# A change to a kernel

A Trainium2 kernel in raw Bass. Each change is traced through the code before it is run; then its result is given, and at the end why.

## The inputs

From the reference program:

~~~python
D_MODEL = 1024
BATCH = 1
SEQ = 1024
DEPTH = 2
CTX_LEN = 256
GRID_W = 64
N_MIXERS = 3
ROPE_BASE = 10000.0
EPS = 1e-6
BLOCK = 128
A_HEADS = 16
A_KV_HEADS = 4
A_GROUP = A_HEADS // A_KV_HEADS
A_HEAD_DIM = D_MODEL // A_HEADS
A_WIDTH = A_HEADS * A_HEAD_DIM
A_KV_WIDTH = A_KV_HEADS * A_HEAD_DIM
A_IN = 2 * A_WIDTH + 2 * A_KV_WIDTH
WINDOW = 128
B_HEADS = 16
B_NOPE = 64
B_ROPE = 32
B_V = 64
B_Q_LORA = D_MODEL // 2
B_KV_LORA = D_MODEL // 4
B_WIDTH = B_HEADS * B_V
B_IN = B_Q_LORA + B_KV_LORA + B_ROPE + B_WIDTH
C_INNER = 2 * D_MODEL
C_HEAD_DIM = 64
C_HEADS = C_INNER // C_HEAD_DIM
C_GROUPS = 4
C_HPG = C_HEADS // C_GROUPS
C_STATE = 128
C_CONV_K = 3
C_CHUNK = 128
C_CONV_DIM = C_INNER + 2 * C_GROUPS * C_STATE
C_IN = C_INNER + C_CONV_DIM + 2 * C_HEADS
DT_MIN = 1e-3
DT_MAX = 1e-1
F32 = jnp.float32
PLE_DIM = 256
RET_HEADS = 4
RET_HEAD_DIM = 128
SB_HEADS = 4
SB_HEAD_DIM = 128
RET_WIDTH = RET_HEADS * RET_HEAD_DIM
SB_WIDTH = SB_HEADS * SB_HEAD_DIM
def setup_inputs(seed=0):
    out = dict(first_inputs(seed))
    for name, value in second_inputs(seed + 1).items():
        if name != "x":
            out[name + "_2"] = value
    return out
def setup_inputs(seed=0):
    import zlib
    import numpy as np
    out = dict(_drawn_inputs(seed))
    spreads = {}
    factors = {'ctx': 3.677,
     'ada_b': 6.358,
     'norm_g': 8.0,
     'a_sink': 8.0,
     'b_q_norm': 8.0,
     'b_w_uq': 3.401,
     'b_kv_norm': 8.0,
     'rwkv_w1_2': 21.515,
     'rwkv_w2_2': 8.0,
     'rwkv_a0_2': 4.103,
     'rwkv_a1_2': 3.935,
     'rwkv_a2_2': 3.957,
     'rwkv_lnx_bias_2': 8.0}
    for name, (base, spread) in spreads.items():
        noise = np.random.default_rng([zlib.crc32(name.encode()), seed]).standard_normal(out[name].shape)
        drawn = base * np.exp(spread * noise) if base else spread * noise
        out[name] = __import__('jax').numpy.asarray(drawn.astype(out[name].dtype))
    for name, factor in factors.items():
        out[name] = (out[name] * factor).astype(out[name].dtype)
    return out
~~~

## The kernel

This version passes the check below. Parts that the changes do not touch are left out, as marked.

~~~python
import math
from contextlib import ExitStack, contextmanager
import numpy as np
import concourse.bass as bass
from concourse import mybir
from concourse.alu_op_type import AluOpType as ALU
F32 = mybir.dt.float32
ACT = mybir.ActivationFunctionType
AX = mybir.AxisListType
P = 128
D = 1024
KD = D // P
CTX_TILES, X_TILES = 2, 8
ALL_TILES = CTX_TILES + X_TILES
BANK = 512
# ... lines 16 to 24 left out
W_HEADS, W_DIM, W_CHUNK = 16, 64, 64
# ... lines 26 to 29 left out
    row = np.repeat(np.arange(n // 64), 64).astype(np.float32)
# ... lines 31 to 56 left out
    scale = f(R_DIM ** -0.5)
# ... lines 58 to 72 left out
def fan(columns, n):
    p, k = columns.shape
    return columns.unsqueeze(2).broadcast_to([p, k, n])
# ... lines 76 to 79 left out
def stage(nc):
    with nc.cleanup_on_exit():
        yield
    nc.all_engine_barrier()
# ... lines 84 to 89 left out
    def __init__(self, eng, sem, per, i=0, before=0):
        self.eng, self.sem, self.per, self.round, self.base, self.n = eng, sem, per, i, i * per + before, 0
        self.signalled = None
    def did(self, instruction, signal=None):
# ... lines 94 to 103 left out
class Weights:
    def __init__(self, nc, mem, name, sources, room=None):
        self.sources = sources
        self.at = {n: mem.enter_context(nc.sbuf_tensor(f"{name}_{n}", shape, F32)) for n, (shape, _) in sources.items()} if room is None else room
        self.arrived = {n: nc.alloc_semaphore(f"{name}_{n}_in") for n in sources}
    def load(self, sp, names=None):
        for n in self.sources if names is None else names:
            shape, source = self.sources[n]
            sp.dma_start(self.at[n][:, :, :] if len(shape) == 3 else self.at[n][:, :, :, :], source).then_inc(self.arrived[n], 16)
class Columns:
    def __init__(self, nc, name, at, sources):
        self.at, self.sources = at, sources
        self.arrived = [nc.alloc_semaphore(f"{name}_in{slot}") for slot in range(2)]
    def load(self, sp, i):
        sp.dma_start(self.at[i % 2], self.sources[i]).then_inc(self.arrived[i % 2], 16)
# ... lines 119 to 123 left out
    def __init__(self, nc, mem, name, core, x, bank, gain, shift, rows, final=None):
        sem = lambda n: nc.alloc_semaphore(f"{name}_{n}")
        self.core, self.x, self.bank, self.gain, self.shift, self.final = core, x, bank, gain, shift, final
        self.squares, self.xn = rows
        self.stat = mem.enter_context(nc.sbuf_tensor(f"{name}_stat", [P, 2], F32))
        self.stat_steps, self.normed, self.xn_made, self.xT_made, self.steps, self.constants_in = (
            sem(n) for n in ("stat_steps", "normed", "xn_made", "xT_made", "steps", "constants_in"))
        self.norms = 1 if final is None else 2
# ... lines 132 to 164 left out
    def __init__(self, nc, mem, name, core, gain, shift, psum, one_row=False, hT=None):
        self.gain, self.shift, self.psum = gain, shift, psum
        self.ident, self.eps = core.ident, core.eps
# ... lines 168 to 171 left out
        self.stat = mem.enter_context(nc.sbuf_tensor(f"{name}_stat", [P, 2], F32))
        self.stat_steps = nc.alloc_semaphore(f"{name}_stat_steps")
        self.xn_made = nc.alloc_semaphore(f"{name}_xn_made")
        self.xT_made = nc.alloc_semaphore(f"{name}_xT_made")
# ... lines 176 to 213 left out
    def __init__(self, nc, mem):
        self.x = mem.enter_context(nc.sbuf_tensor("x_rows", [P, ALL_TILES, D], F32))
        self.ident = mem.enter_context(nc.sbuf_tensor("ident", [P, P], F32))[:, :]
        self.eps = mem.enter_context(nc.sbuf_tensor("eps", [P, 1], F32))
        self.psum = mem.enter_context(nc.psum_tensor("psum", [P, 8 * BANK], F32))
        self.gain = mem.enter_context(nc.sbuf_tensor("modulated_gain", [P, 2, 2, KD], F32))
        self.shift = mem.enter_context(nc.sbuf_tensor("modulated_shift", [P, 2, 2, KD], F32))
        self.silu = mem.enter_context(nc.sbuf_tensor("cond_silu", [P, 2, KD], F32))
        self.pick = mem.enter_context(nc.sbuf_tensor("pick_rows", [P, 2], F32))
        self.hT = mem.enter_context(nc.sbuf_tensor("columns", [P, KD, P], F32))[:, :, :]
    def banks(self, first, n=1):
        return self.psum[:, first * BANK:(first + n) * BANK]
# ... lines 226 to 235 left out
        last = pe.matmul(bank[thin_rows(k % THIN), 0:n], left[:, :, k], right[:, k, :], start=(k < THIN), stop=(k + THIN >= KD))
# ... lines 237 to 241 left out
        sb = lambda name, shape: mem.enter_context(nc.sbuf_tensor(name, shape, F32))
        cond, sig = sb("cond", [P, 2, KD]), sb("cond_sigmoid", [P, 2, KD])
        bias, rows, norm = sb("ada_bias", [2, 2 * D]), sb("ada_rows", [P, 2 * D]), sb("ada_norm", [P, KD])
        slots = sb("ada_slots", [P, BLOCKS, KD, BANK])
        xn, squares, stat = sb("ada_xn", [P, D]), sb("ada_squares", [P, D]), sb("ada_stat", [P, 2])
# ... lines 247 to 252 left out
        col_bank, xT_banks = core.banks(4), core.banks(6, 2)
# ... lines 254 to 276 left out
            def _(act):
                one_table(act)
                act.wait_ge(cond_in, 32)
                act.activation(sig[:, :, :], cond[:, :, :], ACT.Exp, scale=-1.0).then_inc(exp_made, 1)
                act.wait_ge(x0_in, 16)
                act.activation(squares[:, :], core.x[:, 0, :], ACT.Square, accum_out=stat[:, 0:1]).then_inc(stat_steps, 1)
                act.wait_ge(stat_steps, 1)
                act.wait_ge(eps_made, 1)
                act.activation(stat[:, 1:2], stat[:, 0:1], ACT.Ln, scale=1.0 / D, bias=core.eps[:, :]).then_inc(stat_steps, 1)
                act.wait_ge(stat_steps, 2)
                act.activation(stat[:, 1:2], stat[:, 1:2], ACT.Exp, scale=-0.5).then_inc(stat_steps, 1)
# ... lines 288 to 347 left out
    CHUNKS = [(0, c) for c in range(8, 12)] + [(1, c) for c in range(12)]
    def __init__(self, nc, mem, core, a, rows_out):
        sb = lambda n, shape: mem.enter_context(nc.sbuf_tensor(f"later_{n}", shape, F32))
        sem = lambda n: nc.alloc_semaphore(f"later_{n}")
        self.core, self.a, self.rows_out = core, a, rows_out
        self.slots, self.bias = sb("slots", [P, 2, KD, self.WIDTH]), sb("bias", [2, 2, self.WIDTH])
        self.rows, self.sums, self.norm = sb("rows", [P, 2, self.WIDTH]), sb("sums", [2, 2, self.WIDTH]), sb("norm", [P, KD])
        self.slot_in = [sem(f"slot_in{k}") for k in range(2)]
        self.norm_in, self.zeroed, self.used, self.rows_made, self.turned, self.sums_made, self.modulated = (
            sem(n) for n in ("norm_in", "zeroed", "used", "rows_made", "turned", "sums_made", "modulated"))
        self.stored = [sem(f"stored{k}") for k in range(2)]
        self.bank, self.col_bank = core.banks(0), core.banks(1)
# ... lines 360 to 366 left out
        layer, c = self.CHUNKS[n]
# ... lines 368 to 377 left out
        layer, c = self.CHUNKS[n]
# ... lines 379 to 392 left out
        rows = self.rows[:, n % 2, :]
# ... lines 394 to 419 left out
        core, part = self.core, 2 * KD
# ... lines 421 to 427 left out
    dve, heads = steps.eng, u.shape[1]
# ... lines 429 to 439 left out
    NT, H, KV = ALL_TILES, A_HEADS, A_KV * A_DIM
    with ExitStack() as mem:
        sb = lambda n, shape: mem.enter_context(nc.sbuf_tensor(f"{name}_{n}", shape, F32))
        w_kv, table = sb("w_kv", [P, KD, 2 * KV]), sb("table", [P, NT, 2, A_DIM])
        xn, squares, stat = sb("xn", [P, D]), sb("squares", [P, D]), sb("stat", [P, 2])
# ... lines 445 to 452 left out
        xT_banks, q_bank, kv_bank = core.banks(0, 2), [core.banks(2), core.banks(3)], core.banks(4)
# ... lines 454 to 594 left out
    H, PAIRS = A_HEADS, WINDOW_PAIRS
# ... lines 596 to 601 left out
        sb = lambda n, shape: mem.enter_context(nc.sbuf_tensor(f"{name}_{n}", shape, F32))
# ... lines 603 to 621 left out
            def _(sp):
                prefetch(sp)
# ... lines 624 to 774 left out
def gate_and_project(nc, core, name, o, o_from, tiles, weights, late, columns, gate_rows, next_tile, next_gain, next_shift, following, later=None, final=None):
    with ExitStack() as mem:
        sb = lambda n, shape: mem.enter_context(nc.sbuf_tensor(f"{name}_{n}", shape, F32))
        wg0, wg1, wo = (weights.at[n] for n in ("wg0", "wg1", "wo"))
# ... lines 779 to 782 left out
        gate_in, g_made, silu_made, og_made, ogT_made, ogT_read, y_made, y_steps = (
            nc.alloc_semaphore(f"{name}_{n}") for n in (
                "gate_in", "g_made", "silu_made", "og_made", "ogT_made", "ogT_read", "y_made", "y_steps"))
# ... lines 786 to 791 left out
        scratch = [sb("squares", [P, D])[:, :], sb("next_xn", [P, D])[:, :]] if later is None else [row_of(later.slots[:, n, 0:D // later.WIDTH, :]) for n in range(2)]
# ... lines 793 to 795 left out
        ahead = Ahead(nc, mem, f"{name}_next", core, core.x[:, next_tile, :], core.banks(0, 2), next_gain, next_shift, scratch,
                      None if final is None else final_gain[:, :])
# ... lines 798 to 800 left out
        CHUNKS = 0 if later is None else len(later.CHUNKS)
# ... lines 802 to 957 left out
    H, PAIRS = B_HEADS, B_HEADS // 2
# ... lines 959 to 987 left out
        sb = lambda n, shape: mem.enter_context(nc.sbuf_tensor(f"{name}_{n}", shape, F32))
        w = sb("w", [P, KD, LATENTS - B_QL])
        w_q, w_qr, w_k, w_v = sb("w_q", [P, QB, H, B_NOPE]), sb("w_qr", [P, QB, H, B_ROPE]), sb("w_k", [P, VB, H, B_NOPE]), sb("w_v", [P, VB, H, B_V])
        table, gain = sb("table", [P, ALL_TILES, 2, B_ROPE]), sb("latent_gain", [P, QB + VB])
        xn, squares, stat = sb("xn", [P, D]), sb("squares", [P, D]), sb("stat", [P, 2])
# ... lines 993 to 1004 left out
        xT_banks, cq_bank, ckv_bank, cT_banks = core.banks(0, 2), core.banks(2), core.banks(3), core.banks(4, 2)
# ... lines 1006 to 1363 left out
                def load(p):
                    slot = p % 2
                    done = pair_in[slot]
                    both = lambda t: t[2 * p:2 * p + 2].rearrange("h d t -> (h d) t")
                    sp.dma_start(qT[:, slot, :], both(q_dram)).then_inc(done, 16)
                    sp.dma_start(kT[:, slot, :], both(k_dram)).then_inc(done, 16)
                    for h in range(2):
                        for i in range(2):
                            rows = slice(unit(h, i) * B_ROPE, (unit(h, i) + 1) * B_ROPE)
                            sp.dma_start(qr[rows, slot, :], qr_dram[2 * p + h]).then_inc(done, 16)
                    sp.dma_start(v[:, slot, :, :], values_of[:, :, 2 * p * B_V:(2 * p + 2) * B_V]).then_inc(done, 16)
# ... lines 1375 to 1541 left out
def retention(nc, core, a, weights, next_weights, o, hT_dram):
# ... lines 1543 to 1545 left out
    with ExitStack() as mem:
# ... lines 1547 to 1559 left out
        (norm_in, first_in, tables_in, qk_made, z_made, v_moved, silu_made, qk_steps, qT_made, qT_moved, s_made, sT_made, out_made, kv_made, state_made, n_steps,
         rstd_made, g_steps) = (nc.alloc_semaphore(f"{name}_{n}") for n in (
# ... lines 1562 to 1734 left out
def stick_projections(nc, core, a, weights, hT_dram, o, qT, kT, v):
# ... lines 1736 to 1739 left out
    with ExitStack() as mem:
        hT = mem.enter_context(nc.sbuf_tensor(f"{name}_hT", [P, KD, CHUNK * P], F32))
# ... lines 1742 to 1750 left out
            def _(sp):
                def load(t):
                    sp.dma_start(hT[:, :, columns(t)], hT_dram[t]).then_inc(hT_in[t % CHUNK], 16)
                for t in range(CHUNK):
                    load(t)
                sp.wait_ge(turned_made, len(turns) // 2)
                for t in range(CHUNK, LAST):
                    sp.wait_ge(zg_made, order.index(t - CHUNK) + 1)
                    load(t)
            @block.scalar
            def _(act):
                for n, t in enumerate(order):
                    act.wait_ge(zv_made, n + 1)
                    act.activation(v[:, t, :], v_banks[n % 2], ACT.Copy).then_inc(v_moved, 1)
                    act.wait_ge(zg_made, n + 1)
                    act.activation(o[:, t, W:], g_banks[n % 2], ACT.Silu).then_inc(g_moved, 1)
            @block.vector
            def _(dve):
                for n, (c, h, which) in enumerate(turns):
                    if n == len(turns) // 2:
                        dve.wait_ge(zg_made, order.index(CHUNK - 1) + 1)
                        dve.tensor_copy(hT[:, :, columns(LAST)], core.hT).then_inc(hT_in[LAST % CHUNK], 16)
                    dve.wait_ge(turned_made, n + 1)
                    dst = (qT, kT)[which]
                    dve.tensor_copy(dst[:, h, c * CHUNK * P:(c + 1) * CHUNK * P], turned_banks[n % 4]).then_inc(turned_moved, 1)
# ... lines 1776 to 1810 left out
def stick_breaking(nc, core, a, o, qT, kT, v, room, prefetch):
# ... lines 1812 to 1819 left out
    with ExitStack() as mem:
# ... lines 1821 to 1824 left out
        (mask_in, z_made, soft_steps, relu_made, summed, arg_made, w_made, turned, moved, pv_done, o_read) = (
            nc.alloc_semaphore(f"{name}_{n}") for n in (
# ... lines 1827 to 1835 left out
        with nc.Block() as block:
            @block.sync
            def _(sp):
                sp.dma_start(mask[:, :], a["stick_mask"]).then_inc(mask_in, 16)
                prefetch(sp)
# ... lines 1841 to 1899 left out
            def _(pe):
# ... lines 1901 to 1932 left out
                for u in range(len(units)):
                    if u + 2 <= LAST:
                        scores(u + 2)
                    turn(u)
# ... lines 1937 to 1943 stand in the diff
        sb = lambda n, shape: mem.enter_context(nc.sbuf_tensor(f"{name}_{n}", shape, F32))
        wo0, wo1, wg0, wg1, wp = (weights.at[n] for n in ("wo0", "wo1", "wg0", "wg1", "wp"))
# ... lines 1946 to 1961 stand in the diff
        with nc.Block() as block:
            @block.sync
# ... lines 1964 to 1975 stand in the diff
                if final is not None:
                    sp.dma_start(gain[:, :], final[0].partition_broadcast(P)).then_inc(gain_in, 16)
                    with sp.Fori(0, X_TILES) as i:
# ... lines 1979 to 1989 stand in the diff
                    act.activation(oT[:, :, :], blocks(oT_banks), ACT.Copy).then_inc(oT_moved, 1)
                def gate(i):
                    act.wait_ge(pp_made, i)
                    act.activation(pT[:, :, :], blocks(pT_all[:, i, :], PD), ACT.Copy).then_inc(pT_copied, 1)
                    act.wait_ge(g_made, i + 1)
                    act.wait_ge(steps_sem, i * STEPS)
                    act.activation(sig[:, :], g_banks, ACT.Sigmoid).then_inc(sig_made, 1)
# ... lines 1997 to 2000 left out
                def move_xT(i):
                    act.wait_ge(xT_made, i + 1)
                    act.wait_ge(g_made, i)
                    act.activation(xT[:, :, :], blocks(xT_banks), ACT.Copy).then_inc(xT_moved, 1)
                def norm(i):
                    act.wait_ge(steps_sem, (i + 1) * STEPS)
                    act.wait_ge(normed, i)
                    act.activation(squares[:, :], x(i), ACT.Square, accum_out=stat[:, 0:1]).then_inc(stat_steps, 1)
                    act.wait_ge(stat_steps, i * 3 + 1)
                    act.activation(stat[:, 1:2], stat[:, 0:1], ACT.Ln, scale=1.0 / D, bias=core.eps[:, :]).then_inc(stat_steps, 1)
# ... lines 2011 to 2028 stand in the diff
                act.wait_ge(p_moved, X_TILES // PB)
# ... lines 2030 to 2037 stand in the diff
                if final is not None:
                    norm(X_TILES - 3)
# ... lines 2040 to 2048 left out
            def _(dve):
# ... lines 2050 to 2060 left out
                def norm(i):
                    dve.wait_ge(stat_steps, i * 3 + 3)
                    dve.scalar_tensor_tensor(x(i), x(i), stat[:, 1:2], gain[:, :], ALU.mult, ALU.mult).then_inc(normed, 1)
                def tile(i, behind):
                    if behind:
# ... lines 2066 to 2071 stand in the diff
                    dve.wait_ge(gain_in, 16)
# ... lines 2073 to 2078 left out
                if final is not None:
                    norm(X_TILES - 2)
                gate(X_TILES - 1)
                if final is not None:
# ... lines 2083 to 2094 stand in the diff
                    product(pe, y_banks[:, 0:BANK], oT[:, :, :], wo0[:, :, :])
                    product(pe, y_banks[:, BANK:], oT[:, :, :], wo1[:, :, :], y_made)
                def transpose_x(i):
# ... lines 2098 to 2105 stand in the diff
                    product(pe, g_banks[:, 0:BANK], xT[:, :, :], wg0[:, :, :])
# ... lines 2107 to 2134 stand in the diff
                gate(X_TILES - 2)
                transpose_x(X_TILES - 1)
                gate(X_TILES - 1)
def rwkv_projections(nc, core, a, raw, first):
# ... lines 2139 to 2141 left out
    R, K, V, G, W, A = range(STREAMS)
    ORDER = (W, A, K, R, V, G)
    OUTPUTS = (K, A, R, W, V, G)
    with ExitStack() as mem:
# ... lines 2146 to 2154 left out
        small_in, mu_in, lora_in, mix_made, diff_steps, mul_made, down_made, down_moved, out_made, moved, stored_even, stored_odd, ones_made = (
            nc.alloc_semaphore(f"{name}_{n}") for n in (
# ... lines 2157 to 2159 left out
        stored = (stored_even, stored_odd)
# ... lines 2161 to 2163 left out
        with nc.Block() as block:
# ... lines 2165 to 2248 left out
            def _(pe):
# ... lines 2250 to 2278 left out
                def tile(i, ahead):
# ... lines 2280 to 2286 left out
                    if ahead:
                        front.pe_transpose(pe, i + 1)
                    first_product(i, 5)
# ... lines 2290 to 2296 stand in the diff
    LEVELS, GROUPS, GH = 5, 4, W_HEADS // 4
    QUADS, ITEMS = W_HEADS // 4, 8
    UNITS = LEVELS * GROUPS
# ... lines 2300 to 2311 stand in the diff
        T, TT = inv[:, 0, :, :], inv[:, 1, :, :]
# ... lines 2313 to 2320 stand in the diff
        chunk = lambda c: slice(c * C, (c + 1) * C)
        SIGNALS = ("keys_in", "params_in", "ones_made", "r_in", "sw_in", "g_in", "stored", "L_made", "L_moved", "before_made", "own_decay", "kk_made", "less_one", "key_steps",
                   "kk_squared", "ss_steps", "ln_made", "rnorm_made", "bonus_rows", "bonus_made", "x_ready", "y_started", "t_made", "t_moved",
# ... lines 2324 to 2368 left out
        with nc.Block() as block:
            @block.sync
            def _(sp):
# ... lines 2372 to 2397 left out
                for i in range(NT):
                    if i + 1 < NT:
                        sp.wait_ge(q["LC_made"], i + 1)
                        sp.wait_ge(q["own_decay"], i + 1)
                        load_decays(i + 1)
                        if i:
                            sp.wait_ge(q["s_prod"], i * CHUNKS)
# ... lines 2405 to 2410 stand in the diff
                            sp.wait_ge(q["y_started"], 2 * i - 1)
                            load_values(i + 1)
# ... lines 2413 to 2421 stand in the diff
                pool.wait_ge(q["keys_in"], KEY_CONSTS * 16)
                pool.wait_ge(q["params_in"], CONSTS * 16)
                def start_output(i):
                    pool.wait_ge(v_in[i % 2], 16 * (i // 2 + 1))
                    pool.wait_ge(q["bonus_made"], i + 1)
# ... lines 2427 to 2431 left out
                def finish_output(i):
# ... lines 2433 to 2442 left out
                for i in range(NT):
# ... lines 2444 to 2450 left out
                        scale_rows(pool, i + 1)
# ... lines 2452 to 2458 stand in the diff
                copy = lambda out, in_: act.activation(out, in_, ACT.Copy)
                def decays(i):
                    act.wait_ge(q["L_made"], i + 1)
                    if i:
                        act.wait_ge(q["t_made"], (i - 1) * ITEMS + 6)
# ... lines 2464 to 2485 left out
                def means(i):
                    act.wait_ge(q["summed"], i + 1)
                    act.activation(mean[:, :], mean[:, :], ACT.Copy, scale=1.0 / N).then_inc(q["mean_made"], 1)
                def square_deviations(i):
                    act.wait_ge(q["dev_made"], i + 1)
                    act.activation(squares[:, :], dev[:, :], ACT.Square).then_inc(q["dev_squared"], 1)
                def norm_heads(i):
                    act.wait_ge(q["var_made"], i + 1)
                    act.activation(var[:, :], var[:, :], ACT.Ln, scale=1.0 / N, bias=ln_eps[:, :]).then_inc(q["act_steps"], 1)
                    act.wait_ge(q["act_steps"], i + 1)
                    act.activation(var[:, :], var[:, :], ACT.Exp, scale=-0.5).then_inc(q["rstd_made"], 1)
# ... lines 2497 to 2520 left out
                for i in range(NT):
# ... lines 2522 to 2536 left out
                    act.wait_ge(q["hm_made"], i + 1)
                    copy(HmT[:, :, :, :], core.banks(2, 2).rearrange("p (c n t) -> p c n t", c=CHUNKS, n=PAIRS)).then_inc(q["hm_moved"], 1)
                    act.wait_ge(q["tg_made"], i + 1)
# ... lines 2540 to 2548 stand in the diff
                for_heads = lambda t, n: t.unsqueeze(1).broadcast_to([P, n, C])
                grp = lambda t, m: t[:, (m % GROUPS) * GH:(m % GROUPS + 1) * GH, :]
                def sums(i):
                    dve.wait_ge(q["kk_squared"], i + 1)
                    dve.tensor_reduce(norm[:, :], heads(e0[i % 2]), AX.X, ALU.add).then_inc(q["ss_steps"], 1)
# ... lines 2554 to 2558 left out
                def variances(i):
                    dve.wait_ge(q["dev_squared"], i + 1)
                    dve.tensor_reduce(var[:, :], heads(squares), AX.X, ALU.add).then_inc(q["var_made"], 1)
                def deviations(i):
                    dve.wait_ge(q["y_prod"], i + 1)
                    Y = apart(core.banks(6, 2))
                    dve.tensor_reduce(mean[:, :].rearrange("p (n e) -> p n e", e=2), Y, AX.X, ALU.add).then_inc(q["summed"], 1)
                    if i + 1 < NT:
                        mask_quad(i + 1, 1)
                    dve.wait_ge(q["mean_made"], i + 1)
                    if i:
                        dve.wait_ge(q["y_steps"], (i - 1) * Y_STEPS + 3)
                    tt(pairs(heads(dev)), Y, pairs(fan(mean[:, :], N)), ALU.subtract).then_inc(q["dev_made"], 1)
# ... lines 2572 to 2595 left out
                def join(i, m):
                    dve.wait_ge(q["join_made"], i * UNITS + (m + 1))
                    first = 0 if m < UNITS - GROUPS else 1
                    part = inv[:, first:, (m % GROUPS) * GH:(m % GROUPS + 1) * GH, :].rearrange("p u h t -> p u (h t)")
                    tt(part, part, core.banks(4 + m % 4).rearrange("p (u c) -> p u c", u=2)[:, first:, :], ALU.subtract).then_inc(q["joined"], 1)
                def state(i, c):
                    rows = chunk(c)
# ... lines 2603 to 2608 stand in the diff
                    dve.wait_ge(q["eC_made"], i + 1)
                    tt(S[:, :, :], S[:, :, :], fan(eC[:, i % 2, :, c], N), ALU.mult).then_inc(q["s_moved"], 1)
                def first_rows():
                    dve.wait_ge(q["rnorm_made"], 1)
                    tt(heads(kk), heads(kk), fan(norm[:, :], N), ALU.mult).then_inc(q["key_steps"], 1)
# ... lines 2614 to 2640 left out
                for i in range(NT):
# ... lines 2642 to 2654 left out
                    for c in range(CHUNKS):
# ... lines 2656 to 2666 stand in the diff
                head = lambda h: slice(h * N, (h + 1) * N)
                split = lambda h: slice((h % 2) * BANK + (h // 2) * N, (h % 2) * BANK + (h // 2 + 1) * N)
# ... lines 2669 to 2786 left out
                def to_state(i, c):
                    rows = chunk(c)
                    pe.wait_ge(q["u_moved"], i * CHUNKS + (c + 1))
                    for h in range(H):
                        out = core.banks(2)[at(h), (h // 2) * N:(h // 2 + 1) * N]
                        pe.matmul(out, b[i % 2][rows, head(h)], U[rows, h, :], start=True, stop=False)
                        last = pe.matmul(out, k[i % 2][rows, head(h)], v[i % 2][rows, head(h)], start=False, stop=True)
# ... lines 2794 to 2799 stand in the diff
                                last = pe.matmul(core.banks(6, 2)[chunk(c), split(h)], A[chunk(c), 1 + i % 2, h, u, :], right[chunk(c), h, :],
                                                 start=False, stop=True, skip_group_check=True)
                    last.then_inc(q["y_prod"], 1)
# ... lines 2803 to 2812 left out
                for i in range(NT):
                    inverse(i)
                    weigh(i)
                    ahead = i + 1 < NT
# ... lines 2817 to 2820 left out
                    for n in range(3, 6):
                        turn_rows(i + 1, n) if ahead else None
                    from_state(i, 1)
                    if ahead:
# ... lines 2825 to 2832 stand in the diff
                        for n in range(1, QUADS):
# ... lines 2834 to 2836 left out
def program(nc, a, out):
    with ExitStack() as mem:
        core = Core(nc, mem)
        rows = nc.dram_tensor("modulation_rows", [2, 2, 3 * D], F32, kind="Internal").ap()
# ... lines 2841 to 2845 left out
        room = rooms.enter_context(nc.sbuf_tensor("first_weights", [P, KD, BANK], F32))
        both = ExitStack()
        mem.enter_context(both)
        hT = [core.hT, both.enter_context(nc.sbuf_tensor("other_columns", [P, KD, P], F32))[:, :, :]]
        cq_in = nc.alloc_semaphore("latent_w_cq_in")
        with ExitStack() as layer:
# ... lines 2852 to 2855 left out
            first = Weights(nc, layer, "window_first", {"wg0": halves("wg", a["a_w_in"][0][:, D + 2 * A_KV * A_DIM:])["wg0"]}, room={"wg0": room})
# ... lines 2857 to 2871 left out
            with ExitStack() as held:
# ... lines 2873 to 2875 left out
                def following(sp):
# ... lines 2877 to 2887 left out
        row = lambda t: t.rearrange("p k n -> p (k n)")
# ... lines 2889 to 2896 left out
        with ExitStack() as layer:
            o = layer.enter_context(nc.sbuf_tensor("latent_o", [P, X_TILES, D], F32))
            gate_halves = halves("wg", a["b_w_in"][0][:, B_LATENTS:])
            first = Weights(nc, layer, "latent_first", {"wg0": gate_halves["wg0"]}, room={"wg0": room})
# ... lines 2901 to 2913 left out
        even.at.update({f"w{n}": rooms.enter_context(nc.sbuf_tensor(f"room{n}", [P, KD, width], F32)) for n in range(1, 4)})
        weights, room = even, even.at
        with ExitStack() as layer:
            o = layer.enter_context(nc.sbuf_tensor("even_o", [P, X_TILES, D], F32))
            with ExitStack() as held:
# ... lines 2919 to 2923 left out
                output_sources = lambda layer, w_out: {**halves("wo", w_out), **halves("wg", a["ple_gate_2"][layer]),
# ... lines 2925 to 2927 left out
                first = Weights(nc, held, "rwkv_first", {**halves("r", a["odd_w_in_2"][0, 0]), **halves("k", a["odd_w_in_2"][0, 1])},
                                room=rooms_of({"k0": 2, "k1": 3, "r0": 0, "r1": 1}))
                with ExitStack() as heads:
# ... lines 2931 to 2934 left out
                    with stage(nc):
                        stick_breaking(nc, core, a, o, qT, kT, v, [room[f"w{n}"] for n in range(2)], lambda sp: weights.load(sp, ("wo0", "wo1")))
# ... lines 2937 to 2955 stand in the diff
        "rwkv_w2_2", "rwkv_a0_2", "rwkv_a1_2", "rwkv_a2_2", "rwkv_k_k_2", "rwkv_k_a_2", "rwkv_r_k_2", "rwkv_lnx_gain_2",
# ... lines 2957 to 2973 left out
~~~

## The check

Each version is built for the chip and then run in the instruction-level simulator with its race detector on. The run must end, and the outputs must be finite and agree with the reference within bounds. A version can fail by a data race, a semaphore race, a deadlock, NaN or inf, wrong values, a read of memory that it has not written, or a refusal by the build. The simulator fills memory that was never written with NaN and refuses most reads of bytes that still belong to an earlier tile. The race detector takes semaphore waits and drains, with what follows from them, as order. Queue order serves between TensorE's matmuls and transposes, except in the row-tile case below; on another engine it does not order a compute instruction's write after an earlier compute instruction's read, whatever the distance. It also counts as data races, when nothing orders them, two engines on one PSUM bank and 32-partition quadrant, reads included; two matmuls from different row tiles of one tiling mode into one bank and quadrant; and two Pool instructions in which different Q7 cores both read or both write the same 16 partitions, the cores being counted from each operand's start partition. A wait on an engine's compute instruction covers its earlier compute instructions. Most reads of SBUF or PSUM bytes last written under another tensor's name are refused, padding included.

## Change 1, to the kernel above

~~~diff
--- before.py
+++ after.py
@@ -1937,7 +1937,7 @@
                     if u:
                         outputs(u - 1)
                 outputs(LAST)
-def project_and_gate(nc, core, a, name, layer, o, weights, rows=None, final=None, following=None):
+def project_and_gate(nc, core, a, name, layer, heads, rest, weights, rows=None, heads_in=None, last=None, final=None, following=None):
     PD = 2
     PB = BANK // (PD * P)
     with ExitStack() as mem:
@@ -1946,16 +1946,16 @@
         p_rows, pT_all, pT = sb("p_rows", [P, X_TILES, PD * P]), sb("pT_all", [P, X_TILES, PD * P]), sb("pT", [P, PD, P])
         oT, xT, sig, add = sb("oT", [P, KD, P]), sb("xT", [P, KD, P]), sb("sig", [P, D]), sb("add", [P, D])
         o_row, x_row = sb("o_row", [P, D]), sb("x_row", [P, D])
-        (p_in, o_first_in, o_rest_in, o_copied, x_copied, oT_made, oT_moved, y_made, x_summed, xT_made, xT_moved, g_made, sig_made,
+        (p_in, o_rest_in, o_copied, x_copied, oT_made, oT_moved, y_made, x_summed, xT_made, xT_moved, g_made, sig_made,
          p_transposed, p_moved, pT_copied, pp_made, steps_sem) = (
             nc.alloc_semaphore(f"{name}_{n}") for n in (
-                "p_in", "o_first_in", "o_rest_in", "o_copied", "x_copied", "oT_made", "oT_moved", "y_made", "x_summed", "xT_made", "xT_moved",
+                "p_in", "o_rest_in", "o_copied", "x_copied", "oT_made", "oT_moved", "y_made", "x_summed", "xT_made", "xT_moved",
                 "g_made", "sig_made", "p_transposed", "p_moved", "pT_copied", "pp_made", "steps"))
         x = lambda i: core.x[:, i + CTX_TILES, :]
         oT_banks, y_banks, xT_banks, g_banks = (core.banks(n, 2) for n in (0, 2, 4, 6))
         pp_banks = core.banks(4, 2)
         if final is not None:
-            gain, stat, squares = sb("gain", [P, D]), sb("stat", [P, 2]), sb("squares", [P, D])
+            gain, stat, squares = sb("gain", [P, D]), sb("stat", [P, 2]), last.squares
             gain_in, stat_steps, normed, stored = (nc.alloc_semaphore(f"{name}_{n}") for n in ("gain_in", "stat_steps", "normed", "stored"))
         blocks = lambda t, n=KD: t.rearrange("p (k t) -> p k t", k=n)
         STEPS = 2
@@ -1964,12 +1964,11 @@
             def _(sp):
                 if rows is not None:
                     row_tiles = rows.rearrange("(t p) d -> p t d", p=P)
-                    sp.dma_start(o[:, 0:2, :], row_tiles[:, 0:2, :]).then_inc(o_first_in, 16)
-                    weights.load(sp, ("wo0", "wo1"))
+                    sp.dma_start(rest[:, 0, :], row_tiles[:, 2, :]).then_inc(o_rest_in, 16)
                 sp.dma_start(p_rows[:, :, :], a["p_2"][layer, 0].rearrange("(t p) d -> p t d", p=P)).then_inc(p_in, 16)
                 weights.load(sp, ("wg0", "wg1", "wp"))
                 if rows is not None:
-                    sp.dma_start(o[:, 2:, :], row_tiles[:, 2:, :]).then_inc(o_rest_in, 16)
+                    sp.dma_start(rest[:, 1:X_TILES - 3, :], row_tiles[:, 3:X_TILES - 1, :]).then_inc(o_rest_in, 16)
                 if following is not None:
                     sp.wait_ge(y_made, X_TILES)
                     following(sp)
@@ -1979,11 +1978,15 @@
                         hold(sp, normed, i + 1)
                         sp.dma_start(final[1][bass.ds(i * P, P), :], x(i)).then_inc(stored, 16)
                     sp.wait_ge(stored, X_TILES * 16)
+            @block.gpsimd
+            def _(pool):
+                if last is not None:
+                    last.pool_finish(pool, rest[:, X_TILES - 3, :])
             @block.scalar
             def _(act):
-                def copy_o(i):
-                    act.wait_ge(oT_made, i)
-                    act.activation(o_row[:, :], o[:, i, :], ACT.Copy).then_inc(o_copied, 1)
+                def copy_rest(i):
+                    act.wait_ge(oT_made, i + 2)
+                    act.activation(o_row[:, :], rest[:, i, :], ACT.Copy).then_inc(o_copied, 1)
                 def move_oT(i):
                     act.wait_ge(oT_made, i + 1)
                     act.wait_ge(y_made, i)
@@ -2011,18 +2014,19 @@
                     act.wait_ge(stat_steps, i * 3 + 2)
                     act.activation(stat[:, 1:2], stat[:, 1:2], ACT.Exp, scale=-0.5).then_inc(stat_steps, 1)
                 def tile(i, behind):
-                    copy_o(i + 2)
+                    copy_rest(i)
                     move_xT(i)
                     move_oT(i + 2)
                     copy_x(i + 1)
                     if behind:
                         norm(i - 1)
                     gate(i)
-                if rows is not None:
-                    act.wait_ge(o_first_in, 16)
-                copy_o(0)
+                if last is not None:
+                    last.act_means(act)
                 move_oT(0)
-                copy_o(1)
+                if last is not None:
+                    last.act_squares(act)
+                    last.act_norm(act)
                 for t in range(0, X_TILES, PB):
                     act.wait_ge(p_transposed, t // PB + 1)
                     act.activation(pT_all[:, t:t + PB, :], core.banks(4 + t // PB).rearrange("p (t d) -> p t d", t=PB), ACT.Copy).then_inc(p_moved, 1)
@@ -2030,8 +2034,10 @@
                 move_oT(1)
                 copy_x(0)
                 if rows is not None:
-                    act.wait_ge(o_rest_in, 16)
+                    act.wait_ge(o_rest_in, 32)
                 tile(0, False)
+                if last is not None:
+                    act.wait_ge(last.y_done, 1)
                 with act.Fori(1, X_TILES - 2) as i:
                     tile(i, final is not None)
                 move_xT(X_TILES - 2)
@@ -2066,6 +2072,9 @@
                         norm(i - 1)
                     gate(i)
                     residual(i + 2)
+                if last is not None:
+                    last.dve_deviations(dve)
+                    last.dve_variances(dve)
                 residual(0)
                 residual(1)
                 if final is not None:
@@ -2083,12 +2092,18 @@
                     norm(X_TILES - 1)
             @block.tensor
             def _(pe):
-                def transpose_o(i):
+                def transpose_head(n):
+                    if n:
+                        pe.wait_ge(oT_moved, n)
+                    for k in range(KD):
+                        turned = pe.transpose(oT_banks[:, k * P:(k + 1) * P], heads[n][:, k * P:(k + 1) * P], core.ident)
+                    turned.then_inc(oT_made, 1)
+                def transpose_rest(i):
                     pe.wait_ge(o_copied, i + 1)
-                    pe.wait_ge(oT_moved, i)
+                    pe.wait_ge(oT_moved, i + 2)
                     for k in range(KD):
-                        last = pe.transpose(oT_banks[:, k * P:(k + 1) * P], o_row[:, k * P:(k + 1) * P], core.ident)
-                    last.then_inc(oT_made, 1)
+                        turned = pe.transpose(oT_banks[:, k * P:(k + 1) * P], o_row[:, k * P:(k + 1) * P], core.ident)
+                    turned.then_inc(oT_made, 1)
                 def output(i):
                     pe.wait_ge(oT_moved, i + 1)
                     pe.wait_ge(x_summed, i)
@@ -2098,8 +2113,8 @@
                     pe.wait_ge(x_copied, i + 1)
                     pe.wait_ge(steps_sem, i * STEPS)
                     for k in range(KD):
-                        last = pe.transpose(xT_banks[:, k * P:(k + 1) * P], x_row[:, k * P:(k + 1) * P], core.ident)
-                    last.then_inc(xT_made, 1)
+                        turned = pe.transpose(xT_banks[:, k * P:(k + 1) * P], x_row[:, k * P:(k + 1) * P], core.ident)
+                    turned.then_inc(xT_made, 1)
                 def gate(i):
                     pe.wait_ge(xT_moved, i + 1)
                     pe.wait_ge(sig_made, i)
@@ -2107,28 +2122,32 @@
                     product(pe, g_banks[:, BANK:], xT[:, :, :], wg1[:, :, :], g_made)
                     pe.wait_ge(pT_copied, i + 1)
                     product(pe, pp_banks, pT[:, :, :], wp[:, :, :], pp_made)
-                transpose_o(0)
+                if heads_in is not None:
+                    pe.wait_ge(heads_in, 16)
+                transpose_head(0)
                 pe.wait_ge(weights.arrived["wo0"], 16)
                 pe.wait_ge(oT_moved, 1)
                 product(pe, y_banks[:, 0:BANK], oT[:, :, :], wo0[:, :, :])
                 pe.wait_ge(weights.arrived["wo1"], 16)
                 product(pe, y_banks[:, BANK:], oT[:, :, :], wo1[:, :, :], y_made)
-                transpose_o(1)
+                transpose_head(1)
                 pe.wait_ge(p_in, 16)
                 for t in range(X_TILES):
                     for k in range(PD):
                         at = (t % PB * PD + k) * P
-                        last = pe.transpose(core.banks(4 + t // PB)[:, at:at + P], p_rows[:, t, k * P:(k + 1) * P], core.ident)
+                        turned = pe.transpose(core.banks(4 + t // PB)[:, at:at + P], p_rows[:, t, k * P:(k + 1) * P], core.ident)
                     if t % PB == PB - 1:
-                        last.then_inc(p_transposed, 1)
+                        turned.then_inc(p_transposed, 1)
                 output(1)
                 pe.wait_ge(p_moved, X_TILES // PB)
                 transpose_x(0)
                 pe.wait_ge(weights.arrived["wg0"], 16)
                 pe.wait_ge(weights.arrived["wg1"], 16)
                 pe.wait_ge(weights.arrived["wp"], 16)
+                if last is not None:
+                    pe.wait_ge(last.dev_made, 1)
                 with pe.Fori(0, X_TILES - 2) as i:
-                    transpose_o(i + 2)
+                    transpose_rest(i)
                     gate(i)
                     output(i + 2)
                     transpose_x(i + 1)
@@ -2290,7 +2309,48 @@
                 with pe.Fori(0, X_TILES - 1) as i:
                     tile(i, True)
                 tile(X_TILES - 1, False)
-def rwkv_scan(nc, core, a, raw, y_dram):
+class LastOutput:
+    def __init__(self, nc, mem, core):
+        H, N = W_HEADS, W_DIM
+        sb = lambda n, shape: mem.enter_context(nc.sbuf_tensor(f"last_{n}", shape, F32))
+        self.dev, self.squares, self.lnx_g = (sb(n, [P, D]) for n in ("dev", "squares", "lnx_g"))
+        self.mean, self.var, self.ln_eps = sb("mean", [P, H]), sb("var", [P, H]), sb("ln_eps", [P, 1])
+        self.g, self.y = core.x[:, 0, :], core.x[:, 1, :]
+        self.products = core.banks(6, 2).rearrange("p (e n d) -> p n e d", e=2, n=H // 2)
+        self.summed, self.mean_made, self.dev_made, self.dev_squared, self.var_made, self.ln_made, self.rstd_made, self.y_steps, self.y_done = (
+            nc.alloc_semaphore(f"last_{n}") for n in ("summed", "mean_made", "dev_made", "dev_squared", "var_made", "ln_made", "rstd_made", "y_steps", "y_done"))
+    def heads(self, t):
+        return t.rearrange("p (h d) -> p h d", h=W_HEADS)
+    def dve_deviations(self, dve):
+        pairs = lambda t: t.rearrange("p (n e) d -> p n e d", e=2)
+        dve.tensor_reduce(self.mean[:, :].rearrange("p (n e) -> p n e", e=2), self.products, AX.X, ALU.add).then_inc(self.summed, 1)
+        dve.wait_ge(self.mean_made, 1)
+        dve.tensor_tensor(pairs(self.heads(self.dev[:, :])), self.products, pairs(fan(self.mean[:, :], W_DIM)), ALU.subtract).then_inc(self.dev_made, 1)
+    def dve_variances(self, dve):
+        dve.wait_ge(self.dev_squared, 1)
+        dve.tensor_reduce(self.var[:, :], self.heads(self.squares[:, :]), AX.X, ALU.add).then_inc(self.var_made, 1)
+    def act_means(self, act):
+        act.wait_ge(self.summed, 1)
+        act.activation(self.mean[:, :], self.mean[:, :], ACT.Copy, scale=1.0 / W_DIM).then_inc(self.mean_made, 1)
+    def act_squares(self, act):
+        act.wait_ge(self.dev_made, 1)
+        act.activation(self.squares[:, :], self.dev[:, :], ACT.Square).then_inc(self.dev_squared, 1)
+    def act_norm(self, act):
+        act.wait_ge(self.var_made, 1)
+        act.activation(self.var[:, :], self.var[:, :], ACT.Ln, scale=1.0 / W_DIM, bias=self.ln_eps[:, :]).then_inc(self.ln_made, 1)
+        act.wait_ge(self.ln_made, 1)
+        act.activation(self.var[:, :], self.var[:, :], ACT.Exp, scale=-0.5).then_inc(self.rstd_made, 1)
+    def pool_finish(self, pool, out):
+        dev = self.dev[:, :]
+        pool.wait_ge(self.rstd_made, 1)
+        pool.tensor_tensor(self.heads(dev), self.heads(dev), fan(self.var[:, :], W_DIM), ALU.mult).then_inc(self.y_steps, 1)
+        pool.wait_ge(self.y_steps, 1)
+        pool.tensor_tensor(dev, dev, self.lnx_g[:, :], ALU.mult).then_inc(self.y_steps, 1)
+        pool.wait_ge(self.y_steps, 2)
+        pool.tensor_tensor(dev, dev, self.y, ALU.add).then_inc(self.y_steps, 1)
+        pool.wait_ge(self.y_steps, 3)
+        pool.tensor_tensor(out, dev, self.g, ALU.mult).then_inc(self.y_done, 1)
+def rwkv_scan(nc, core, a, raw, y_dram, last_output, dead_rows, head_rows, load_weights, heads_in):
     name = "rs"
     NT, H, N, PAIRS, CHUNKS = X_TILES, W_HEADS, W_DIM, W_HEADS // 2, P // W_CHUNK
     C = W_CHUNK
@@ -2300,12 +2360,12 @@
     with ExitStack() as mem:
         sb = lambda n, shape: mem.enter_context(nc.sbuf_tensor(f"{name}_{n}", shape, F32))
         row = lambda n: sb(n, [P, D])
-        two = lambda n: [row(f"{n}{k}") for k in range(2)]
-        r, kk, sw, e1, e2, t1, squares, dev = (row(n) for n in ("r", "kk", "sw", "e1", "e2", "t1", "squares", "dev"))
-        k, b, v, e0 = two("k"), two("b"), two("v"), two("e0")
+        r, kk, sw, e1, e2, t1 = dead_rows[0:6]
+        squares, dev, lnx_g, mean, var, ln_eps = (last_output.squares, last_output.dev, last_output.lnx_g, last_output.mean, last_output.var, last_output.ln_eps)
+        k, b, v, e0 = ([ahead, row(n)] for n, ahead in (("k1", dead_rows[6]), ("b1", dead_rows[7]), ("v1", head_rows[:, 0, :]), ("e01", head_rows[:, 1, :])))
         g, y = core.x[:, 0, :], core.x[:, 1, :]
         PARAMS = ("rwkv_k_k_2", "rwkv_k_a_2", "rwkv_r_k_2", "rwkv_lnx_gain_2", "rwkv_lnx_bias_2")
-        k_k, k_a, r_k, lnx_g, lnx_b = (row(n) for n in ("k_k", "k_a", "r_k", "lnx_g", "lnx_b"))
+        k_k, k_a, r_k, lnx_b = (row(n) for n in ("k_k", "k_a", "r_k", "lnx_b"))
         xT, bT, kT = sb("xT", [P, 2, PAIRS, 2, P]), sb("bT", [P, PAIRS, P]), sb("kT", [P, PAIRS, P])
         A = sb("A", [P, 3, H, 2, C])
         inv, Z = sb("inverse", [P, 2, H, C]), sb("Z", [P, H, C])
@@ -2313,8 +2373,8 @@
         U, G, HmT, S = sb("U", [P, H, N]), sb("G", [P, H, N]), sb("HmT", [P, CHUNKS, PAIRS, C]), sb("S", [P, PAIRS, N])
         decay_upto, decay_of, levels, masks = sb("decay_upto", [P, P]), sb("decay_of", [P, CHUNKS]), sb("levels", [P, LEVELS, C]), sb("masks", [P, 2, 2, C])
         first_level, chunk_ident = sb("first_level", [P, 2, C]), sb("chunk_ident", [P, C])
-        eC, bonus, norm, mean, var = sb("eC", [P, 2, PAIRS, CHUNKS]), sb("bonus", [P, 2, H]), sb("norm", [P, H]), sb("mean", [P, H]), sb("var", [P, H])
-        ln_eps, minus_one = sb("ln_eps", [P, 1]), sb("minus_one", [P, 1])
+        eC, bonus, norm = sb("eC", [P, 2, PAIRS, CHUNKS]), sb("bonus", [P, 2, H]), sb("norm", [P, H])
+        minus_one = sb("minus_one", [P, 1])
         heads = lambda t: t[:, :].rearrange("p (h d) -> p h d", h=H)
         apart = lambda banks: banks.rearrange("p (e n d) -> p n e d", e=2, n=PAIRS)
         pairs = lambda t: t.rearrange("p (n e) d -> p n e d", e=2)
@@ -2405,6 +2465,12 @@
                             load_keys(i + 1)
                         sp.wait_ge(q["x_ready"], i * 4 + 3)
                         load_queries(i + 1)
+                    else:
+                        sp.wait_ge(q["LC_made"], NT)
+                        sp.wait_ge(q["t_made"], NT * ITEMS)
+                        sp.wait_ge(q["bonus_made"], NT)
+                        sp.wait_ge(q["s_prod"], (NT - 1) * CHUNKS)
+                        load_weights(sp)
                     if i:
                         if i + 1 < NT:
                             sp.wait_ge(q["y_prod"], i)
@@ -2413,9 +2479,11 @@
                         sp.wait_ge(q["y_done"], i)
                         sp.dma_start(y_dram[at(i - 1), :], y).then_inc(q["stored"], 16)
                         load_gates(i)
-                sp.wait_ge(q["y_done"], NT)
-                sp.dma_start(y_dram[at(NT - 1), :], y).then_inc(q["stored"], 16)
-                sp.wait_ge(q["stored"], NT * 16)
+                sp.wait_ge(q["hm_made"], NT - 1)
+                sp.wait_ge(q["y_prod"], NT - 1)
+                sp.wait_ge(q["stored"], (NT - 1) * 16)
+                sp.dma_start(head_rows[:, :, :], y_dram.rearrange("(t p) d -> p t d", p=P)[:, 0:2, :]).then_inc(heads_in, 16)
+                sp.wait_ge(q["g_in"], NT * 16)
             @block.gpsimd
             def _(pool):
                 tt = pool.tensor_tensor
@@ -2452,7 +2520,6 @@
                     if i:
                         finish_output(i - 1)
                 start_output(NT - 1)
-                finish_output(NT - 1)
             @block.scalar
             def _(act):
                 one_table(act)
@@ -2540,9 +2607,6 @@
                     act.activation(U[:, :, :], core.banks(4, 2).rearrange("p (h d) -> p h d", h=H), ACT.Copy, scale=-1.0).then_inc(q["tg_moved"], 1)
                     if i + 1 < NT:
                         prepare(i + 1)
-                means(NT - 1)
-                square_deviations(NT - 1)
-                norm_heads(NT - 1)
             @block.vector
             def _(dve):
                 tt = dve.tensor_tensor
@@ -2603,6 +2667,8 @@
                     dve.wait_ge(q["u_made"], i * CHUNKS + (c + 1))
                     dve.wait_ge(q["tg_moved"], i + 1)
                     tt(pairs(U[rows, :, :]), pairs(U[rows, :, :]), apart(core.banks(0, 2)[rows, :]), ALU.subtract).then_inc(q["u_moved"], 1)
+                    if i * CHUNKS + c + 1 == NT * CHUNKS:
+                        return
                     dve.wait_ge(q["s_prod"], i * CHUNKS + (c + 1))
                     tt(S[:, :, :], S[:, :, :], core.banks(2).rearrange("p (n d) -> p n d", n=PAIRS), ALU.add).then_inc(q["s_summed"], 1)
                     dve.wait_ge(q["s_summed"], i * CHUNKS + (c + 1))
@@ -2656,11 +2722,9 @@
                         state(i, c)
                     if i + 1 < NT:
                         mask_quad(i + 1, 0)
-                    deviations(i)
-                    if i + 1 < NT:
+                        deviations(i)
                         for n in range(2, QUADS):
                             mask_quad(i + 1, n)
-                variances(NT - 1)
             @block.tensor
             def _(pe):
                 at = lambda h: slice((h % 2) * N, (h % 2 + 1) * N)
@@ -2794,6 +2858,7 @@
                     last.then_inc(q["s_prod"], 1)
                 def within(i):
                     pe.wait_ge(q["y_state"], (i + 1) * CHUNKS)
+                    pe.wait_ge(q["u_moved"], (i + 1) * CHUNKS)
                     for h in range(H):
                         for u, right in enumerate((U, heads(v[i % 2]))):
                             for c in range(CHUNKS):
@@ -2825,8 +2890,7 @@
                         turn_rows(i + 1, 6)
                         turn_rows(i + 1, 7)
                         chunk_decays(i + 1)
-                    to_state(i, 1)
-                    if ahead:
+                        to_state(i, 1)
                         quad(i + 1, 0)
                     within(i)
                     if ahead:
@@ -2937,19 +3001,25 @@
             with ExitStack() as held:
                 weights.at["wp"] = held.enter_context(nc.sbuf_tensor("output0_wp", [P, 2, D], F32))
                 with stage(nc):
-                    project_and_gate(nc, core, a, "pg0", 0, o, weights, following=lambda sp: first.load(sp, ("k0", "k1")))
+                    project_and_gate(nc, core, a, "pg0", 0, [o[:, n, :] for n in range(2)], o[:, 2:, :], weights, following=lambda sp: first.load(sp, ("k0", "k1")))
         raw = nc.dram_tensor("rwkv_raw", [6, X_TILES * P, D], F32, kind="Internal").ap()
         y = nc.dram_tensor("rwkv_y", [X_TILES * P, D], F32, kind="Internal").ap()
         with stage(nc):
             rwkv_projections(nc, core, a, raw, first)
         rooms.close()
-        with stage(nc):
-            rwkv_scan(nc, core, a, raw, y)
         with ExitStack() as layer:
-            o = layer.enter_context(nc.sbuf_tensor("odd_o", [P, X_TILES, D], F32))
-            weights = Weights(nc, layer, "output1", output_sources(1, a["odd_w_out_2"][0]))
+            wo = layer.enter_context(nc.sbuf_tensor("output1_wo", [P, KD, D], F32))
+            heads = layer.enter_context(nc.sbuf_tensor("odd_heads", [P, 2, D], F32))
+            last = LastOutput(nc, layer, core)
+            weights = Weights(nc, layer, "output1", output_sources(1, a["odd_w_out_2"][0]), room={f"wo{n}": wo[:, :, n * BANK:(n + 1) * BANK] for n in range(2)})
+            heads_in = nc.alloc_semaphore("odd_heads_in")
             with stage(nc):
-                project_and_gate(nc, core, a, "pg1", 1, o, weights, rows=y, final=(a["final_gain_2"], out))
+                rwkv_scan(nc, core, a, raw, y, last, [wo[:, k, :] for k in range(KD)], heads, lambda sp: weights.load(sp, ("wo0", "wo1")), heads_in)
+            rest = layer.enter_context(nc.sbuf_tensor("odd_rest", [P, X_TILES - 2, D], F32))
+            weights.at.update({n: layer.enter_context(nc.sbuf_tensor(f"output1_{n}", weights.sources[n][0], F32)) for n in ("wg0", "wg1", "wp")})
+            with stage(nc):
+                project_and_gate(nc, core, a, "pg1", 1, [heads[:, n, :] for n in range(2)], rest, weights, rows=y, heads_in=heads_in, last=last,
+                                 final=(a["final_gain_2"], out))
 _INS = ["x", "c", "ctx", "c_ctx", "ada_w", "ada_b", "norm_g", "final_g", "a_w_in", "a_sink", "a_w_out", "b_w_in", "b_q_norm",
         "b_w_uq", "b_kv_norm", "b_w_ukv", "b_w_out", "p_2", "norm_gain_2", "final_gain_2", "ple_proj_2", "ple_gate_2",
         "even_w_in_2", "even_w_out_2", "ret_gn_gain_2", "odd_mu_2", "odd_w_in_2", "odd_w_out_2", "rwkv_w0_2", "rwkv_w1_2",
~~~

### Trace

1. Hunks in order.
 - `project_and_gate` signature: `o` becomes `heads`, `rest`, and `heads_in`, `last` are new.
 - Its semaphores lose `o_first_in`; `squares` becomes `last.squares`.
 - SP: one row into `rest[:, 0, :]`, then four into `rest[:, 1:5, :]`, both on `o_rest_in`.
 - New Pool block: `last.pool_finish` into `rest[:, 5, :]`.
 - ACT: `copy_rest`, plus `act_means`, `act_squares`, `act_norm`; waits on `o_rest_in` 32 and `y_done` 1.
 - DVE: `dve_deviations`, `dve_variances` before `residual(0)`.
 - PE: `transpose_head`, `transpose_rest`; waits on `heads_in` and `dev_made`.
 - `LastOutput`: SBUF dev, squares, lnx_g, mean, var, ln_eps; PSUM banks 6 and 7 as `products`; core.x rows 0 and 1.
 - `rwkv_scan`: eight rows lie in `wo`, two in `heads`; weight load at i = 7; last output, last state update and last `to_state` removed; `within` gains a `u_moved` wait.
 - `program`: allocation order and arguments.

2. Does everything fit in the last stage? Bytes per partition, small tensors padded to 32. Core: 40960 + 512 + 32 + 128 + 128 + 64 + 32 + 4096 = 45952. `LastOutput`: 12288 + 64 + 64 + 32 = 12448. wo 32768, heads 8192, rest 24576, wg0 and wg1 32768, wp 8192, which with `LastOutput` makes 118944. Stage: p_rows 8192, pT_all 8192, pT 1024, oT and xT 8192, sig, add, o_row and x_row 16384, gain 4096, stat 32, together 46112. The total is 211008 against about 208 KiB, so about 1800 remain. `other_columns` would add 4096, and its close is in lines left out. The old scan bounds it: 21 rows at 86016, plus xT 16384, bT and kT 8192, A 24576, inv 8192, Z 4096, U and G 8192, HmT 4096, S 2048 and about 3600 of tables, on top of 45952, is about 211340. That version built, and another 4096 would have passed the limit, so `other_columns` is gone by then.

3. Is the scan's size changed? Old rows: 8 + 8 + 5 = 21. New: wo 8, heads 2, `LastOutput` 3, second copies 4, parameters 4, again 21. It closes on that count.

4. Weight load at i = 7. NT = 8 and tile 7 uses index 1 of k, b, v, e0, so `dead_rows[6]` and `[7]` last serve tile 6. `s_prod` at 7 * 2 = 14 covers `to_state(6, 1)`, which reads `b[0]` and `k[0]`. `LC_made` 8, `t_made` 64 and `bonus_made` 8 stand for tile 7's readers of r, kk, sw, e1, e2 and t1. Most of those readers are in lines left out. The `turn_rows(i + 1, 7)` call precedes `to_state(i, 1)` at i = 6, so `t_made` 64 does not depend on PE's work at i = 7. No cycle is visible. The names agree too: `wo0` and `wo1` are views of `output1_wo`.

5. Head rows. `heads` holds `v[0]` and `e0[0]`. The DMA waits on `hm_made` 7, `y_prod` 7 and `stored` 112. `y_prod` 7 is `within(6)`, PE's last product with `v[0]`. `stored` 112 covers all seven stores, so rows 0 and 1 of `y_dram` have landed. The rest stage reads rows 2..6 from DRAM and computes row 7 on chip: 1 + 4 + 1 = 6 slots of `rest`.

6. Removed scan work. `state(7, 1)` returns after `u_moved` 16, matching the dropped `to_state(7, 1)`, and `within(7)` now waits `u_moved` 16. `finish_output(7)` goes together with the waits on `y_done` 8 and `stored` 128. `start_output(7)` still writes `y`, and the DMA of gates is held by `g_in` 128. ACT loses means, squares and norm for tile 7, and DVE loses deviations and variances, which reappear in `LastOutput`.

7. Semaphore handshake in the last stage. DVE reduce gives `summed` 1; ACT `act_means` gives `mean_made` 1; DVE subtract gives `dev_made` 1; ACT square gives `dev_squared` 1; DVE gives `var_made` 1; ACT gives `ln_made`, `rstd_made`; Pool finishes. ACT's `move_oT(0)` needs PE's `transpose_head(0)`, which waits only on `heads_in`. No circular wait appears. `copy_rest(i)` waits `oT_made` i + 2: trip 0 needs 2, trip 5 needs 7, and `transpose_rest(i)` waits `oT_moved` i + 2. `rest[:, 5, :]` is read under `y_done` 1.

8. Does the Pool finish touch legal memory? dev, var, lnx_g, y, g and rest are all SBUF, and the operations depend on `y_steps` 1, 2, 3. `last.squares` is reused by ACT `norm(0)` only at trip 1, after `y_done`, and that follows DVE's variance read through `var_made`. This holds.

9. Who may write banks 6 and 7 while `products` is live? DVE reads them twice: the reduce (`summed`) and, after `mean_made`, the subtract (`dev_made`). PE waits on `last.dev_made` just before its Fori, ahead of `gate(0)` writing `g_banks`. Is that PE's first write there? With PD = 2, PB = 512 // 256 = 2. The p transposes write `core.banks(4 + t // PB)`: t = 0, 1 bank 4; t = 2, 3 bank 5; t = 4, 5 bank 6; t = 6, 7 bank 7. That loop stands before the `dev_made` wait.

10. Does something earlier on PE imply `dev_made`? Its waits before the loop are `heads_in` 16, `arrived["wo0"]`, `oT_moved` 1, `arrived["wo1"]`, `oT_moved` 1 inside `transpose_head(1)`, and `p_in` 16. The DMAs carry no order with DVE. `oT_moved` 1 comes from `move_oT(0)`, which ACT issues after `act_means` and before `act_squares`. It follows `summed` 1, so it covers the reduce. The subtract starts after `mean_made`, in parallel with `move_oT(0)`, and ACT learns of its end only in `act_squares`. `p_moved` is waited on by PE only after all eight transposes. Nothing therefore orders the DVE subtract's read of banks 6 and 7 against the transposes for t = 4..7.

11. The same pair also concerns bank and quadrant. The Trainium skill's PSUM page says TensorE writing and VectorE reading one bank and quadrant together is a collision, which the chip does not arbitrate. If PE were early, `dev` would also read transposed p values, but PE must first run the y products and `transpose_head(1)`, so values may survive while the order is still missing.

12. Weighing. The p transposes into banks 6 and 7 against `dve_deviations`' second read are unordered whatever the timing, since no semaphore path exists. Space and the handshake close; the weight load rests partly on unseen lines and would be the same kind of fault. Wrong values are only possible on some schedules and rank below. The forecast is a data race on PSUM banks 6 and 7.

Verdict before the run: it fails with a data race (chance of passing: 4 in 100).

### Result

The version failed with a data race.

~~~text
PsumBankConflict: PSUM bank conflict (core 0): PE WRITE(psum) and the earlier DVE READ(psum) both use PSUM bank 6, partitions 0-31, and nothing orders them: the earlier instruction is DVE instruction #2874 and engine PE is only synchronized with DVE instructions through #2873.
Prior Instruction I-30607 : DVE TensorTensor wait:S[last_mean_made]>=1 out=[dt.float32@last_dev_set:[[1024, 128], [1, 1024]]] in=[dt.float32@psum_set+3072:[[4096, 128], [64, 8], [512, 2], [1, 64]], dt.float32@last_mean_set:[[16, 128], [1, 16], [0, 64]]] op=AluOpType.subtract  update:S[last_dev_made]++1
Current Instruction I-30738 :  PE Matmult out=[dt.float32@psum_set+3072:[[4096, 128], [1, 128]]] in=[dt.float32@ident_set:[[128, 128], [1, 128]], dt.float32@pg1_p_rows_set+1024:[[2048, 128], [1, 128]]] start_tensor_calc=True stop_tensor_calc=True is_transpose=True tile_size=(128, 128) tile_position=(0, 0) 
~~~

## Trying a fix

Steps 9 and 10 found it. I-30607, DVE #2874, is the subtract of `dve_deviations`; I-30738 is the t = 4, k = 0 transpose into bank 6. PE is synchronized only through #2873, the reduce. The `dev_made` wait must precede the p transposes, which also covers bank 7.

~~~diff
--- before.py
+++ after.py
@@ -2132,4 +2132,6 @@
                 product(pe, y_banks[:, BANK:], oT[:, :, :], wo1[:, :, :], y_made)
                 transpose_head(1)
+                if last is not None:
+                    pe.wait_ge(last.dev_made, 1)
                 pe.wait_ge(p_in, 16)
                 for t in range(X_TILES):
@@ -2145,6 +2147,4 @@
                 pe.wait_ge(weights.arrived["wg1"], 16)
                 pe.wait_ge(weights.arrived["wp"], 16)
-                if last is not None:
-                    pe.wait_ge(last.dev_made, 1)
                 with pe.Fori(0, X_TILES - 2) as i:
                     transpose_rest(i)
~~~

With `dev_made` 1 ahead of every p transpose, both DVE reads of banks 6 and 7 finish before PE overwrites them, and `gate(0)` stays covered. DVE needs only `act_means` to get there, and that needs only `summed`, so no cycle arises. The wait moves without new space or counts. The scan already ran through to this stage; what remains is a fault hidden later in it, such as the `rest` or `squares` handover, though the printed waits cover both. Chance of passing: 87 in 100.

The patched version passed the check.

The run confirms the placement for the check's schedules: the conflict is gone and no second fault shows; the patched version was not run on a chip. The patch cures the fault by moving one wait. It gives up the possible overlap of the subtract with the transposes for t = 0 to 3, which write banks 4 and 5; a wait just before t = 4 would also have served, so the words above that the wait must precede the p transposes hold only for those of t = 4 to 7. Nothing of the change is undone.

## Why change 1 failed

The rule is the check's: two engines on one PSUM bank and 32-partition quadrant need an order, reads included. The Trainium skill's PSUM page agrees and names the error `PSUM_COLLISION`. Before the change, `deviations(NT - 1)` ran inside the scan's stage, and `nc.all_engine_barrier()` parted it from these transposes. A chip would be harmed if the two overlap, and a late subtract would read transposed p values; not run.

The trace in hindsight. Steps 9, 10 and 12 decided it and hold on the point that matters: the wait on `last.dev_made` stood behind the first writes to banks 6 and 7.

Step 2 is false in two numbers, "about 3600 of tables" and the sum "about 211340" that follows from it. The printed small tensors, from `decay_upto` to `minus_one`, come to 4128 bytes, giving 211872. Adding 4096 still passes about 208 KiB, so its conclusion stands. Step 10's "all eight transposes" is a miscount: the loop makes `X_TILES` × `PD` = 8 × 2 = 16 transposes, over eight values of t. Its point, that `p_moved` is waited on only after the loop, holds.

Steps 2, 4, 5 and 6 rest partly on left-out lines. The patched version keeps the same allocations, weight load and scan cuts, so its pass settles the space, hang and ordering doubts for the check only.

To carry over. When the last readers of PSUM banks move past a stage barrier into the next stage, find every access that another engine makes there to the same bank and quadrant, reads and indexed writes such as those to `core.banks(4 + t // PB)` included. Check that each is ordered against every moved read, not just the first.
